# A change to a kernel

A Trainium2 kernel in raw Bass. Each change is traced through the code before it is run; then its result is given, and at the end why.

## The inputs

From the reference program:

~~~python
D_MODEL = 1024
BATCH = 1
SEQ = 256
DEPTH = 2
N_META = 16
N_EVEN = (DEPTH + 1) // 2
N_ODD = DEPTH // 2
EPS = 1e-5
D_SSD = D_MODEL // 2
SSD_HEADDIM = 64
SSD_HEADS = D_SSD // SSD_HEADDIM
SSD_GROUPS = 2
SSD_STATE = 128
SSD_CONV = 5
SSD_CHUNK = 128
SSD_CONV_DIM = D_SSD + 2 * SSD_GROUPS * SSD_STATE
D_DIFF = D_MODEL // 2
DIFF_HEADDIM = 64
DIFF_HEADS = D_DIFF // (2 * DIFF_HEADDIM)
ROPE_THETA = 500000.0
ROPE_DIM = DIFF_HEADDIM // 4
Q_BLOCK = 128
IN_AB = D_SSD + SSD_CONV_DIM + 2 * SSD_HEADS + 3 * D_DIFF
D_HYENA = D_MODEL
HYENA_SHORT = 3
HYENA_BANDS = 16
HYENA_EMB = 2 * HYENA_BANDS + 1
HYENA_FILTER_WIDTH = 64
HYENA_SHIFT = 0.05
HYENA_TARGET = 1e-2
HYENA_FAST_DECAY = 0.3
HYENA_SLOW_DECAY = 1.5
D_FF = 2816
N_EXPERTS = 8
TOP_K = 2
D_FF_EXPERT = 3584
kernel_name = 'hybrid_ssd_diffattn_hyena_moe_encoder'
F32 = jnp.float32
~~~

The reference program's inputs, by name, type and shape:

~~~text
x: float32 [1, 256, 1024]
meta_tokens: float32 [16, 1024]
norm_mix_even: float32 [1, 1024]
w_in_ab: float32 [1, 1024, 3088]
ssd_conv_w: float32 [1, 5, 1024]
ssd_conv_b: float32 [1, 1024]
ssd_a_log: float32 [1, 2, 8]
ssd_dt_bias: float32 [1, 2, 8]
ssd_d: float32 [1, 2, 8]
ssd_norm_w: float32 [1, 512]
diff_lambda: float32 [1, 4, 64]
diff_subln_w: float32 [1, 128]
w_out_ab: float32 [1, 1024, 1024]
norm_ffn_even: float32 [1, 1024]
ffn_w_gate: float32 [1, 1024, 2816]
ffn_w_up: float32 [1, 1024, 2816]
ffn_w_down: float32 [1, 2816, 1024]
norm_mix_odd: float32 [1, 1024]
hy_w_in: float32 [1, 1024, 3072]
hy_b_in: float32 [1, 3072]
hy_conv_w: float32 [1, 3, 3072]
hy_conv_b: float32 [1, 3072]
hy_f_w1: float32 [1, 33, 64]
hy_f_b1: float32 [1, 64]
hy_f_w2: float32 [1, 64, 64]
hy_f_b2: float32 [1, 64]
hy_f_w3: float32 [1, 64, 64]
hy_f_b3: float32 [1, 64]
hy_f_w4: float32 [1, 64, 2048]
hy_f_freq: float32 [1, 3, 64]
hy_skip: float32 [1, 1024]
hy_w_out: float32 [1, 1024, 1024]
hy_b_out: float32 [1, 1024]
norm_ffn_odd: float32 [1, 1024]
moe_router: float32 [1, 1024, 8]
moe_w_gate: float32 [1, 8, 1024, 3584]
moe_w_up: float32 [1, 8, 1024, 3584]
moe_w_down: float32 [1, 8, 3584, 1024]
final_norm: float32 [1024]
~~~

## The kernel

This version passes the check below. Parts that the changes do not touch are left out, as marked.

~~~python
from contextlib import ExitStack
import math
import numpy as np
import concourse.bass as bass
from concourse import mybir
F32 = mybir.dt.float32
F32R = mybir.dt.float32r
BF16 = mybir.dt.bfloat16
I32 = mybir.dt.int32
ALU = mybir.AluOpType
ACT = mybir.ActivationFunctionType
AX = mybir.AxisListType
P = 128
# ... lines 14 to 16 left out
META = 16
# ... lines 18 to 27 left out
FEXP = 3584
NE = 8
# ... lines 30 to 33 left out
CAP = 128
WIDE = 512
STAGES = FEXP // WIDE
LATER = 2 * SEQ // (CAP + 1)
# ... lines 38 to 42 left out
C_NME, C_CW, C_CB, C_SNW, C_SUB, C_NFE, C_NMO, C_BIN, C_SKIP, C_BOUT, C_A = 0, 8, 48, 56, 60, 61, 69, 77, 101, 109, 117
# ... lines 44 to 48 left out
K_AT = {}
# ... lines 50 to 55 left out
def shape_constants():
    f32 = np.float32
    c = np.zeros((P, K_ALL), f32)
    def put(name, a):
        at, n = K_AT[name]
        c[:a.shape[0], at:at + n] = a.reshape(a.shape[0], n)
# ... lines 62 to 113 left out
class Steps:
    def __init__(self, eng, chain):
        self.eng, self.chain, self.count, self.i, self.per = eng, chain, {}, None, {}
    def __call__(self, ins, sem=None):
        sem = self.chain if sem is None else sem
        ins.then_inc(sem, 1)
        n = self.count[id(sem)] = self.count.get(id(sem), 0) + 1
        self.eng.wait_ge(sem, n if self.i is None or id(sem) not in self.per else self.per[id(sem)] * self.i + n)
# ... lines 122 to 126 left out
    def end(self, times):
# ... lines 128 to 131 left out
def tile_order():
# ... lines 133 to 167 left out
    for h in range(ATT):
        add("at", 3 * h, 3)
# ... lines 170 to 182 left out
    add("down", 0, 8)
# ... lines 184 to 200 left out
ORDER = tile_order()
NUMBER = {key: n for n, key in enumerate(ORDER)}
CREDIT = {"hy": 8, "gate": 4, "up": 4}
def trunk(nc, A, out):
    ctx = ExitStack()
    with ctx:
        sems = {}
        def sem(name):
            if name not in sems:
                sems[name] = ctx.enter_context(nc.semaphore(name))
            return sems[name]
        def sb(name, shape, dt=F32):
            return ctx.enter_context(nc.sbuf_tensor(name, shape, dt))
        ps = [ctx.enter_context(nc.psum_tensor(f"ps{i}", [P, 512], F32)) for i in range(8)]
        bank = [ps[(len(ORDER) + 2 + b) % 8] for b in range(8)]
# ... lines 216 to 240 left out
        def overlay(name, at, *dims):
            with ExitStack() as early:
                if at:
                    early.enter_context(nc.sbuf_tensor(name + "_at", [P, at], F32))
                return early.enter_context(nc.sbuf_tensor(name, [P] + list(dims), F32R))
# ... lines 246 to 249 left out
        with ExitStack() as early:
            raw = early.enter_context(nc.sbuf_tensor("raw", [P, 6, 2048], F32))
        w_lo = sb("w_lo", [P, 6, 2048], F32R)
        w_hi = sb("w_hi", [P, 6, 2048], F32R)
        xg_hi = sb("xg_hi", [P, KT, CAP], F32R)
        xg_lo = sb("xg_lo", [P, KT, CAP], F32R)
        eh_hi = sb("eh_hi", [P, 4, CAP], F32R)
        eh_lo = sb("eh_lo", [P, 4, CAP], F32R)
# ... lines 258 to 261 left out
        esg = sb("esg", [P, WIDE])
        eh = sb("eh", [P, WIDE])
# ... lines 264 to 270 left out
        osb2 = raw[:, 0, :].rearrange("p (t d) -> p t d", t=2)
        def const(name, *dims):
            at, n = K_AT[name]
            a = ktab[:, at:at + n]
# ... lines 275 to 277 left out
        CK, SK, CI, SI, US, WC = const("ck", 2), const("sk", 2), const("ci", 2), const("si", 2), const("us", 2), const("wc", KT)
# ... lines 279 to 281 left out
        def area(at, a, b=None, c=None):
            n = a * (b or 1) * (c or 1)
            assert at + n <= arena_n, (at, n)
            v = arena[:, at:at + n]
# ... lines 286 to 316 left out
        KR = area(0, 2, D)
        KI = area(2048, 2, D)
        kfb = area(6144, 3, 2 * D)
        KE = area(12288, 2, D)
        KO = area(14336, 2, D)
# ... lines 322 to 368 left out
        def last_tile(n):
# ... lines 370 to 376 left out
            if n < B_HY:
                return ("down", (n - B_DN) // 2 * 2 + (n - B_DN) % 2)
# ... lines 379 to 382 left out
        moe = {n: A[n] for n in ("moe_w_gate", "moe_w_up", "moe_w_down")}
        @block.sync
        def _(sp):
            for tt in range(2):
                sp.dma_start(xtok[:, tt, :], A["x"][0, tt * P:(tt + 1) * P, :]).then_inc(sem(f"x{tt}_in"), 16)
            sp.dma_start(prow[C_NME:C_NME + KT, 0, :], A["norm_mix_even"].rearrange("e (t p) -> (e t) p", p=P)).then_inc(sem("nme_in"), 16)
            for n, (src, k) in enumerate(stream[0:2]):
                sp.dma_start(slot(n, k), src).then_inc(slot_in[n % RING], 16)
            rows = [(0, C_CW, A["ssd_conv_w"].rearrange("e k (t p) -> (e k t) p", p=P)),
# ... lines 392 to 404 left out
            for k in range(SHORT):
                rows.append((1, 24 * k, A["hy_conv_w"][0, k:k + 1, D:].rearrange("e (t p) -> (e t) p", p=P)))
                rows.append((1, 24 * k + 16, A["hy_conv_w"][0, k:k + 1, 0:D].rearrange("e (t p) -> (e t) p", p=P)))
            for which, at, src in rows:
                sp.dma_start(prow[at:at + src.shape[0], which, :], src).then_inc(sem("param_in"), 16)
            for k, name in enumerate(("hy_f_b1", "hy_f_b2", "hy_f_b3")):
                sp.dma_start(prow[k:k + 1, 2, 0:64], A[name]).then_inc(sem("param_in"), 16)
            sp.dma_start(prow[3:6, 2, 0:64], A["hy_f_freq"][0]).then_inc(sem("param_in"), 16)
            assert len(rows) + 4 == 24
            for n, (src, k) in enumerate(stream):
                if n < 2:
                    continue
                if n >= RING:
                    sp.wait_ge(sem("tile_ready"), NUMBER[last_tile(n - RING)] + 1)
                if n == B_DN + 4:
                    sp.dma_start(win, A["k_window"]).then_inc(sem("filter_in"), 16)
                    sp.wait_ge(sem("xn2_ready"), KT)
                    sp.dma_start(fw4[0:64, :], A["hy_f_w4"][0]).then_inc(sem("filter_in"), 16)
                sp.dma_start(slot(n, k), src).then_inc(slot_in[n % RING], 16)
            sp.wait_ge(sem("hyena_done"), 1)
            def load_gu(j, S, e, s, wait):
                if wait:
                    sp.wait_ge(sem("gu_used"), 4 * S + (j - 3))
                src = moe[("moe_w_gate", "moe_w_up")[j // 2]][0, bass.ds(e, 1), WIDE * (j % 2):WIDE * (j % 2) + WIDE, WIDE * s:WIDE * s + WIDE]
                dst = raw[:, j, :].rearrange("p (k n) -> p k n", k=4)
                sp.dma_start(dst, src.rearrange("e (k p) n -> p (e k) n", p=P)).then_inc(sem(f"unit_in{j}"), 16)
            def load_d(j, S, e, s, wait):
                if wait:
                    sp.wait_ge(sem("d_used"), 2 * S + (j - 1))
                src = moe["moe_w_down"][0, bass.ds(e, 1), WIDE * s + 256 * j:WIDE * s + 256 * j + 256, :]
                dst = raw[:, 4 + j, :].rearrange("p (k n) -> p k n", k=2)
                sp.dma_start(dst, src.rearrange("e (k p) n -> p (e k) n", p=P)).then_inc(sem(f"unit_in{4 + j}"), 16)
            def item(i, e, before=None):
                first = before is None
                for j in range(4):
                    load_gu(j, STAGES * i, e, 0, not first)
                for j in range(2):
                    if first:
                        load_d(j, 0, e, 0, False)
                    else:
                        load_d(j, STAGES * i - 1, before, STAGES - 1, True)
                for s in range(1, STAGES):
                    for j in range(4):
                        load_gu(j, STAGES * i + s, e, s, True)
                    for j in range(2):
                        if s > 1 or not first:
                            load_d(j, STAGES * i + (s - 1), e, s - 1, s > 1 or not first)
            item(0, 0)
            with sp.Fori(1, NE) as i:
                item(i, i, i - 1)
            sp.wait_ge(sem("later_table"), 1)
            more = sp.value_load(tab[0:1, 0:1], min_val=0, max_val=LATER)
            with sp.If(more > 0):
                with sp.Fori(0, more) as j:
                    before = sp.value_load(tab[0:1, bass.ds(j + 1, 1)], min_val=0, max_val=NE - 1)
                    e = sp.value_load(tab[0:1, bass.ds(j + 2, 1)], min_val=0, max_val=NE - 1)
# ... lines 461 to 467 stand in the diff
                    c = slice(512 * half, 512 * half + 512)
                    sp.dma_start(out[0, tt * P:(tt + 1) * P, c], osb2[:, tt, c]).then_inc(sem("out_done"), 16)
            sp.wait_ge(sem("out_done"), 64)
        @block.gpsimd
        def _(pool):
            g = Steps(pool, sem("pool_chain"))
            g(nc.gpsimd.memset(ones[:], 1.0), sem("pool_consts"))
            g(nc.gpsimd.memset(eps[:], EPS), sem("pool_consts"))
            g(nc.gpsimd.memset(xsum, 1.0), sem("pool_consts"))
            g(nc.gpsimd.memset(ind[:], 0.0))
            g(nc.gpsimd.memset(ind[:, 3:4], 1.0), sem("pool_consts"))
            pool.wait_ge(sem("table_in"), 32)
            for h in range(HEADS):
                pool.wait_ge(sem("dt_ready"), 1)
                if h >= 2:
                    pool.wait_ge(sem("m_ready"), h - 1)
                for tt, (t0, n) in enumerate(TOKS):
                    g(nc.gpsimd.tensor_scalar(W1[0:n, h % 2, tt, :], UB[0:n, tt, :], dtw[0:n, 4, 16 * tt + 8 + h:16 * tt + 9 + h],
                                              None, ALU.mult), sem("w1_ready"))
                for j in ((), (), (0,), (1,), (2,), (3,), (4,), (5, 6, 7))[h]:
                    pool.wait_ge(used("proj"), 13 + j)
                    g(nc.gpsimd.tensor_tensor(by_cos[:, j, :], qk[:, j, :], cosT, ALU.mult), sem("by_cos"))
            for lt in range(2):
                pool.wait_ge(sem("kt_scaled"), lt + 1)
                g(nc.gpsimd.tensor_tensor(KO[:, lt, :], kfb[:, lt, 0:D], kfb[:, lt, D:2 * D], ALU.subtract), sem("ko_ready"))
            g(nc.gpsimd.memset(late, 0.0))
            pool.wait_ge(sem("coef_ready"), 1)
            pool.wait_ge(sem("v_ready"), 1)
            for m in range(1, META + 1):
                c = slice(META - m, META)
                v_m = hyc[:, 8:16, META - m:META - m + 1].to_broadcast([P, KT, m])
                g(nc.gpsimd.tensor_tensor(latep[:, :, 0:m], coefn[:, :, 0:m], v_m, ALU.mult))
                g(nc.gpsimd.tensor_tensor(late[:, :, c], late[:, :, c], latep[:, :, 0:m], ALU.add), sem("late_ready") if m == META else None)
            for k in range(4):
                half, ft = k // 2, k % 2
                c = slice(512 * half, 512 * half + 512)
                pool.wait_ge(sem("prod_ready"), 4 * k + 4)
                g(nc.gpsimd.tensor_tensor(YR[:, ft, c], prod[:, 0, :], prod[:, 1, :], ALU.subtract), sem("spec_ready"))
                g(nc.gpsimd.tensor_tensor(YI[:, ft, c], prod[:, 2, :], prod[:, 3, :], ALU.add), sem("spec_ready"))
        @block.scalar
        def _(act):
# ... lines 509 to 511 left out
            def copy(group, k, dst, part=P, cols=slice(0, T), scale=1.0):
                t = ready(act, group, k)
                a(nc.scalar.activation(dst, t[0:part, cols], ACT.Copy, scale=scale), used(group))
# ... lines 515 to 521 left out
            def turned_in(k):
                t = ready(act, "xin", k)
                if k < 4:
                    tt, half = k // 2, k % 2
                    a(nc.scalar.activation(hT[:, 4 * half:4 * half + 4, META + P * tt:META + P * tt + P],
                                           t[:, :].rearrange("p (a b) -> p a b", a=4), ACT.Copy), used("xin"))
                else:
                    a(nc.scalar.activation(hT[:, :, 0:META], t[:, 0:P].rearrange("p (a b) -> p a b", a=8), ACT.Copy), used("xin"))
# ... lines 530 to 543 left out
            def parameters():
                t = ready(act, "param", 0)
                a(nc.scalar.activation(par[:, C_CW:C_A], t[:, C_CW:C_A], ACT.Copy))
                a(nc.scalar.activation(par[:, C_HCW:C_B], t[:, C_HCW:C_B], ACT.Copy))
                a(nc.scalar.activation(par[0:64, C_FV:C_FV + 6], t[0:64, C_FV:C_FV + 6], ACT.Copy), used("param"))
# ... lines 549 to 589 left out
            a(nc.scalar.activation(dtw[:, 6, 0:32], t[:, 0:32], ACT.Copy))
            a(nc.scalar.activation(dtw[0:META, 6, 32:48], t[0:META, 32:48], ACT.Copy), used("cs"))
# ... lines 592 to 596 left out
            def decay_rows(h):
                for way, dst in ((0, M[:, h % 4]), (1, RB[:, h % 2])):
# ... lines 599 to 601 left out
                    for tt, (t0, n) in enumerate(TOKS):
                        a(nc.scalar.activation(dst[0:n, tt, :], t[0:n, 0:T], ACT.Relu, scale=-1.0,
# ... lines 604 to 637 left out
            def turned_map(h):
                for kt, (k0, n) in enumerate(TOKS):
                    copy("at", 3 * h + kt, aT[0:n, h % 2, kt, :], n)
# ... lines 641 to 668 left out
            def ring_high(n, i=0, k=KT):
                act.wait_ge(slot_in[n % RING], 16 * (n // RING + 1) + 16 * i)
                nc.scalar.activation((ring_hi if n < B_HY else ring_hi2)[:, n % 2, 0:256 * k], ring[:, n % RING, 0:256 * k], ACT.Copy).then_inc(sem("ring_high"), 1)
# ... lines 672 to 682 left out
            def norm_high(first):
                for k in range(KT):
                    act.wait_ge(sem("xn_plain"), first + k + 1)
                    nc.scalar.activation(xn_hi[:, k, :], xn[:, k, :], ACT.Copy).then_inc(sem("xn_high"), 1)
# ... lines 687 to 696 left out
            with act.Fori(0, 5) as i:
# ... lines 698 to 700 left out
                a.end(5)
# ... lines 702 to 706 left out
            for d in range(8):
                if d % 2 == 0:
                    act.wait_ge(sem("half_done"), d // 2 + 1)
                else:
                    act.wait_ge(sem("tile_ready"), NUMBER[("down", d)] + 1)
                if d < 6:
                    ring_high(B_DN + d + 2, 0, 11)
                if d % 2:
                    squares("down", "squares3", d - 1)
                    squares("down", "squares3", d)
# ... lines 717 to 723 left out
            for k in range(8):
                ft, half = k // 4, k % 2
                dst = KR if k % 4 < 2 else KI
                copy("kspec", k, dst[:, ft, 512 * half:512 * half + 512], P, slice(0, 512))
# ... lines 728 to 732 left out
            def first_tap(i, b):
# ... lines 734 to 737 left out
                if isinstance(i, int):
                    column, o = (lambda at: par[:, at + j:at + j + 1]), hyc[:, j, :]
                else:
                    column, o = (lambda at: par[:, bass.ds(j + at, 1)]), hyc[:, bass.ds(j, 1), :].rearrange("p a t -> p (a t)")
                a(nc.scalar.activation(pad[:, b, 1:1 + T], ps[n % 8][:, 0:T], ACT.Identity, bias=column(C_BIN)), used("hy"))
                a(nc.scalar.activation(o, pad[:, b, 0:T], ACT.Identity, bias=column(C_HCB), scale=column(C_HCW)), sem("tap0_ready"))
            with act.Fori(0, 2) as i:
# ... lines 745 to 749 left out
                a.end(2)
# ... lines 751 to 758 left out
            def high_gu(j, S):
                act.wait_ge(sem(f"unit_in{j}"), 16 * S + 16)
                nc.scalar.activation(w_hi[:, j, :], raw[:, j, :], ACT.Copy).then_inc(sem("gu_high"), 1)
            def high_d(j, S):
                act.wait_ge(sem(f"unit_in{4 + j}"), 16 * S + 16)
                nc.scalar.activation(w_hi[:, 4 + j, :], raw[:, 4 + j, :], ACT.Copy).then_inc(sem("d_high"), 1)
# ... lines 765 to 778 left out
            def silu(S):
                act.wait_ge(sem("gu_used"), 4 * S + 2)
                nc.scalar.activation(esg[:], bank[0][:, :], ACT.Silu).then_inc(sem("sg_ready"), 1)
            def turned_high(S):
                act.wait_ge(sem("turned"), S + 1)
                nc.scalar.activation(eh_hi[:].rearrange("p a b -> p (a b)"), bank[2][:, :], ACT.Copy).then_inc(sem("eh_high"), 1)
            def gathered_high(i):
                for half in range(2):
                    act.wait_ge(sem("gather_ready"), 2 * i + half + 1)
                    nc.scalar.activation(xg_hi[:, 4 * half:4 * half + 4, :].rearrange("p a b -> p (a b)"), bank[6 + half][:, :],
                                         ACT.Copy).then_inc(sem("xg_high"), 1)
            def result_high(n):
                act.wait_ge(sem("d_used"), 2 * STAGES * n)
                for half in range(2):
                    c = slice(512 * half, 512 * half + 512)
                    nc.scalar.activation(ye_hi[:, c], bank[4 + half][:, :], ACT.Identity, scale=gslot[:, 0:1]).then_inc(sem("ye_high"), 1)
            def scatter_table(i):
                act.wait_ge(sem("sel_turned"), i + 1)
                nc.scalar.activation(SELT[:], bank[3][:, 0:SEQ], ACT.Copy).then_inc(sem("selt_ready"), 1)
                nc.scalar.activation(gslot[:], bank[3][:, SEQ:SEQ + 1], ACT.Copy).then_inc(sem("gslot_ready"), 1)
            def item(i, first=False):
                S = STAGES * i
                if not first:
                    high_gu(0, S)
                    high_gu(1, S)
                gathered_high(i)
                if not first:
                    high_gu(2, S)
                    high_gu(3, S)
                for s in range(STAGES):
                    if s == 1 and not first:
                        act.wait_ge(sem("gslot_ready"), i)
                        result_high(i)
                    if s == 4:
                        scatter_table(i)
                    if s or not first:
                        high_d(0, S + (s - 1))
                        turned_high(S + (s - 1))
                        high_d(1, S + (s - 1))
                    silu(S + s)
                    if s < STAGES - 1:
                        for j in range(4):
                            high_gu(j, S + (s + 1))
            item(0, True)
            with act.Fori(1, NE) as i:
                item(i)
            act.wait_ge(sem("later_table"), 1)
            more = act.value_load(tab[0:1, 0:1], min_val=0, max_val=LATER)
            with act.If(more > 0):
# ... lines 828 to 836 stand in the diff
            for c in range(4):
                act.wait_ge(sem("comb_used"), 4 * more + (4 * NE - 3 + c))
                k = slice(2 * c, 2 * c + 2)
                nc.scalar.activation(sq[:, k, 0:SEQ], hT[:, k, META:T], ACT.Square).then_inc(sem("final_squares"), 1)
            for tt in range(2):
                act.wait_ge(sem("final_ss"), tt + 1)
                nc.scalar.activation(rstd[:, tt:tt + 1], bank[tt][:, 0:1], ACT.Sqrt, bias=eps[:, 0:1], scale=1.0 / D).then_inc(sem("final_root"), 1)
            act.wait_ge(sem("final_rstd"), 1)
            for tt in range(2):
                act.wait_ge(sem("final_turn"), 3 + tt)
                nc.scalar.activation(osb2[:, tt, 512:1024], bank[4 + tt][:, :], ACT.Identity, scale=rstd[:, tt:tt + 1]).then_inc(sem("out_ready_act"), 1)
        @block.vector
        def _(dve):
            v = Steps(dve, sem("dve_chain"))
            V = nc.vector
            def mult_add(out_, in0, scalar, in1, s=None, op0=ALU.mult, op1=ALU.add):
                v(V.scalar_tensor_tensor(out=out_, in0=in0, scalar=scalar, in1=in1, op0=op0, op1=op1), s)
            def norm(group, col, toks=slice(0, T), s=None, weights=par):
                n = toks.stop - toks.start
                dve.wait_ge(used(group), 1)
                v(V.reciprocal(rstd[:, 0:n], rstd[:, 0:n]))
                for k in range(KT):
                    mult_add(xn[:, k, 0:n], hT[:, k, toks], par[:, col + k:col + k + 1], rstd[:, 0:n], s, ALU.mult, ALU.mult)
            def square(lo, hi, s, toks=slice(0, T)):
                v(V.tensor_tensor(sq[:, lo:hi, toks], hT[:, lo:hi, toks], hT[:, lo:hi, toks], ALU.mult), s)
            v(V.memset(xp, 0.0))
            V.memset(crd[:, 0:1], 0.0).then_inc(used("up"), CREDIT["up"])
            V.memset(crd[:, 1:2], 0.0).then_inc(sem("taps_ready"), 8)
            v(V.memset(dtw, 0.0))
            row_squares = sq[:].rearrange("p k t -> p (k t)")[:, D:2 * D]
            dve.wait_ge(sem("pool_consts"), 4)
            dve.wait_ge(sem("x1_in"), 16)
            v(V.tensor_tensor(row_squares, xtok[:, 1, :], xtok[:, 1, :], ALU.mult))
            v(V.tensor_reduce(xsum[:, 1:2], row_squares, AX.X, ALU.add), sem("x1_sum"))
            t = ready(dve, "nme", 0)
            v(V.tensor_copy(par[:, C_NME:C_NME + KT], t[:, 0:KT]), used("nme"))
            dve.wait_ge(sem("x_root"), 1)
# ... lines 874 to 910 left out
            def filter_argument(k):
# ... lines 912 to 915 left out
                v(V.tensor_scalar(x1, x1, ROUND, None, ALU.subtract))
# ... lines 917 to 959 left out
            v(V.tensor_tensor(lam[:, 4:5], lam[:, 3:4], lam[:, 2:3], ALU.subtract))
# ... lines 961 to 964 left out
            def combine(item, k, dst, exps):
# ... lines 966 to 971 left out
                mult_add(dst, pk[:, 1, :], stat[:, k1, 3:4], pk[:, 0, :], sem("a_ready"))
# ... lines 973 to 986 left out
            def softmaxes(h):
                if h >= 2:
                    dve.wait_ge(used("at"), 3 * (h - 1))
# ... lines 990 to 1016 left out
            def ring_low(n, i=0, k=KT):
# ... lines 1018 to 1020 left out
                V.tensor_tensor(ring_lo[:, n % RING, c], ring[:, n % RING, c], high.bitcast(F32), ALU.subtract).then_inc(sem("ring_split"), 1)
# ... lines 1022 to 1024 left out
            def split_norm(col, s):
                for k in range(KT + 1):
# ... lines 1027 to 1029 left out
                    if k >= 1:
                        dve.wait_ge(sem("xn_high"), KT + k)
                        V.tensor_tensor(xn_lo[:, k - 1, :], xn[:, k - 1, :], xn_hi[:, k - 1, :].bitcast(F32), ALU.subtract).then_inc(sem(s), 1)
            def weighted_low(k, col):
                dve.wait_ge(sem("xn_high"), k + 1)
                V.scalar_tensor_tensor(out=xn_lo[:, k, :], in0=hT[:, k, :], scalar=par[:, col + k:col + k + 1], in1=xn_hi[:, k, :].bitcast(F32),
                                       op0=ALU.mult, op1=ALU.subtract).then_inc(sem("xn2_ready"), 1)
# ... lines 1037 to 1055 left out
            def up(i, b):
# ... lines 1057 to 1060 left out
                hi, lo = (a[:, 4 * i + b, :] if isinstance(i, int) else a[:, bass.ds(4 * i + b, 1), :].rearrange("p a t -> p (a t)")
# ... lines 1062 to 1064 left out
                v(V.tensor_tensor(lo, h, hi.bitcast(F32), ALU.subtract), sem("ffh_ready"))
# ... lines 1066 to 1072 left out
            with dve.Fori(0, 5) as i:
# ... lines 1074 to 1076 left out
                v.end(5)
# ... lines 1078 to 1083 left out
            for d in range(8):
                if d % 2:
                    for j in (d - 1, d):
                        t = ready(dve, "down", j)
                        v(V.tensor_tensor(ffp[:, j % 2, :], t[:, 0:T], rstd[:], ALU.mult))
                        v(V.tensor_tensor(hT[:, j, :], hT[:, j, :], ffp[:, j % 2, :], ALU.add), used("down"))
# ... lines 1090 to 1121 left out
            def taps(i, b):
# ... lines 1123 to 1126 left out
                else:
                    o = hyc[:, bass.ds(j, 1), :].rearrange("p a t -> p (a t)")
                    w1, w2 = par[:, bass.ds(j + C_HCW + 24, 1)], par[:, bass.ds(j + C_HCW + 48, 1)]
# ... lines 1130 to 1133 left out
            with dve.Fori(0, 2) as i:
# ... lines 1135 to 1139 left out
                v.end(2)
# ... lines 1141 to 1165 left out
            def low_gu(j, S):
                dve.wait_ge(sem("gu_high"), 4 * S + (j + 1))
                V.tensor_tensor(w_lo[:, j, :], raw[:, j, :], w_hi[:, j, :].bitcast(F32), ALU.subtract).then_inc(sem("gu_split"), 1)
            def low_d(j, S):
                dve.wait_ge(sem("d_high"), 2 * S + (j + 1))
                V.tensor_tensor(w_lo[:, 4 + j, :], raw[:, 4 + j, :], w_hi[:, 4 + j, :].bitcast(F32), ALU.subtract).then_inc(sem("d_split"), 1)
# ... lines 1172 to 1177 left out
            def turned_rows_low(half):
                group = ("xk", "xm")[half]
                for tt in range(2):
# ... lines 1181 to 1183 left out
                    v(V.scalar_tensor_tensor(out=xtk_lo[:, tt, c], in0=t[:, :], scalar=rs[:, tt:tt + 1], in1=xtk_hi[:, tt, c].bitcast(F32),
                                             op0=ALU.mult, op1=ALU.subtract), used(group))
# ... lines 1186 to 1209 left out
            v(V.tensor_tensor(by_tok(sh), by_tok(lg), over_e(m1[:, 0:2]), ALU.subtract), sem("logit_shift"))
# ... lines 1211 to 1213 left out
            def column(table, tt, i):
                return table[:, NI * tt + i:NI * tt + i + 1] if isinstance(i, int) else table[:, bass.ds(i + NI * tt, 1)]
# ... lines 1216 to 1235 left out
            def hidden(S):
                dve.wait_ge(sem("sg_ready"), S + 1)
                dve.wait_ge(sem("gu_used"), 4 * S + 4)
                V.tensor_tensor(eh[:], esg[:], bank[1][:, :], ALU.mult).then_inc(sem("h_ready"), 1)
            def turned_low(S):
                dve.wait_ge(sem("eh_high"), S + 1)
                V.tensor_tensor(eh_lo[:].rearrange("p a b -> p (a b)"), bank[2][:, :],
                                eh_hi[:].rearrange("p a b -> p (a b)").bitcast(F32), ALU.subtract).then_inc(sem("eh_split"), 1)
            def gathered_low(i):
                for half in range(2):
                    dve.wait_ge(sem("xg_high"), 2 * i + half + 1)
                    k = slice(4 * half, 4 * half + 4)
                    V.tensor_tensor(xg_lo[:, k, :].rearrange("p a b -> p (a b)"), bank[6 + half][:, :],
                                    xg_hi[:, k, :].rearrange("p a b -> p (a b)").bitcast(F32), ALU.subtract).then_inc(sem("xg_split"), 1)
            def result_low(n):
                for half in range(2):
                    c = slice(512 * half, 512 * half + 512)
                    dve.wait_ge(sem("ye_high"), 2 * n + (half - 1))
                    V.scalar_tensor_tensor(out=ye_lo[:, c], in0=bank[4 + half][:, :], scalar=gslot[:, 0:1], in1=ye_hi[:, c].bitcast(F32),
                                           op0=ALU.mult, op1=ALU.subtract).then_inc(sem("ye_split"), 1)
            def add_result(i, c):
                dve.wait_ge(sem("comb_ready"), 4 * i - 4 + c + 1)
                V.tensor_tensor(hT[:, 2 * c:2 * c + 2, META:T], hT[:, 2 * c:2 * c + 2, META:T],
                                bank[6 + c % 2][:, :].rearrange("p (a b) -> p a b", a=2), ALU.add).then_inc(sem("comb_used"), 1)
            def later_table():
                v(V.tensor_reduce(tabf[0:1, 0:1], flag[0:1, :], AX.X, ALU.add))
                v(V.tensor_tensor_scan(nth_at, flag, flag, 0.0, ALU.add, ALU.bypass))
                v(V.tensor_tensor(nth_at, nth_at, flag, ALU.subtract))
# ... lines 1264 to 1275 left out
            def item(i, first=False):
                S = STAGES * i
                if not first:
                    low_gu(0, S)
                    hidden(S - 1)
                    low_gu(1, S)
                gathered_low(i)
                if first:
                    later_table()
                else:
                    low_gu(2, S)
                    low_gu(3, S)
                for s in range(STAGES):
                    if s == 1 and not first:
                        result_low(i)
                    if s or not first:
                        low_d(0, S + (s - 1))
                        turned_low(S + (s - 1))
                        low_d(1, S + (s - 1))
                    if s == 1 and not first:
                        add_result(i, 0)
                        add_result(i, 1)
                    if s == 5:
                        dve.wait_ge(sem("sel_turned"), i + 1)
                        select(i + 1)
                        select_gates(i + 1)
                    if s < STAGES - 1:
                        low_gu(0, S + (s + 1))
                        hidden(S + s)
                        low_gu(1, S + (s + 1))
                        if s == 1 and not first:
                            add_result(i, 2)
                            add_result(i, 3)
                        low_gu(2, S + (s + 1))
                        low_gu(3, S + (s + 1))
            item(0, True)
            with dve.Fori(1, NE) as i:
                item(i)
            more = dve.value_load(tab[0:1, 0:1], min_val=0, max_val=LATER)
            with dve.If(more > 0):
                with dve.Fori(0, more) as j:
# ... lines 1317 to 1325 stand in the diff
                dve.wait_ge(sem("comb_used"), 4 * more + (4 * NE - 3 + c))
                for k in (2 * c, 2 * c + 1):
                    V.tensor_scalar(xn[:, k, 0:SEQ], hT[:, k, META:T], par[:, C_FIN + k:C_FIN + k + 1], None, ALU.mult).then_inc(sem("final_xn"), 1)
            dve.wait_ge(sem("final_root"), 2)
            V.reciprocal(rstd[:, 0:2], rstd[:, 0:2]).then_inc(sem("final_rstd"), 1)
            dve.wait_ge(sem("final_rstd"), 1)
            for tt in range(2):
                dve.wait_ge(sem("final_turn"), tt + 1)
                V.tensor_scalar(osb2[:, tt, 0:512], bank[2 + tt][:, :], rstd[:, tt:tt + 1], None, ALU.mult).then_inc(sem("out_ready_dve"), 1)
        @block.tensor
        def _(pe):
            def open_tile(group, k):
                n = NUMBER[(group, k)]
                if n >= 8:
                    g, j = ORDER[n - 8]
                    if g == "vspec":
                        pe.wait_ge(sem("prod_ready"), 2 * j + 2)
                    else:
                        pe.wait_ge(used(g), j + 1 + CREDIT.get(g, 0))
                return ps[n % 8]
            def close(ins):
                ins.then_inc(sem("tile_ready"), 1)
            def mm(o, l, r, start=True, stop=True):
                return nc.tensor.matmul(o, l, r, start=start, stop=stop)
            def product(o, hi, lo, moving, start, stop):
                mm(o, hi, moving[0], start, False)
                mm(o, hi, moving[1], False, False)
                return mm(o, lo, moving[0], False, stop)
            def split_block(n, k=KT):
                return [a.rearrange("p (k n) -> p k n", k=k) for a in ((ring_hi if n < B_HY else ring_hi2)[:, n % 2, 0:256 * k], ring_lo[:, n % RING, 0:256 * k])]
            def turn(o, src, n=P):
                return nc.tensor.transpose(o, src, ident[0:n, 0:n])
            def arrived(n):
                pe.wait_ge(slot_in[n % RING], 16 * (n // RING + 1))
            def linear(group, j0, n, rhs, cols=T, coming=None):
                arrived(n)
                w = slot(n)
# ... lines 1363 to 1480 left out
            def turn_map(h):
                pe.wait_ge(sem("a_ready"), 3 + 2 * h)
                for kt, (k0, m) in enumerate(TOKS):
                    o = open_tile("at", 3 * h + kt)
# ... lines 1485 to 1488 left out
            def values(h):
                o = open_tile("o", h)
                pe.wait_ge(used("at"), 3 * h + 3)
# ... lines 1492 to 1531 left out
            def spread(k, rows, row, part):
                o = open_tile("nb", k)
                close(mm(o[:, 0:T], sel8[0:rows, P * row:P * row + P], csr[0:rows, part, :]))
# ... lines 1535 to 1569 left out
            def swiglu_columns(i, c, first=False):
                for part in range(2):
# ... lines 1572 to 1574 left out
                    for j in range(2):
# ... lines 1576 to 1581 left out
                        for k in range(KT):
# ... lines 1583 to 1588 left out
                            last = product(o[:, 0:T], w_hi_[:, k, m], w_lo_[:, k, m], (xn_hi[:, k, :], xn_lo[:, k, :]), k == 0, k == KT - 1)
# ... lines 1590 to 1596 left out
            for b in range(4):
                for half in range(2):
# ... lines 1599 to 1601 left out
                    if half == 0:
                        o2 = [open_tile("down", 2 * b + j) for j in range(2)]
                    for j in range(2):
                        for k in range(11):
# ... lines 1606 to 1608 left out
                            last = product(o2[j][:, 0:T], w_hi_[:, k, m], w_lo_[:, k, m], (ffh_hi[:, 11 * half + k, :], ffh_lo[:, 11 * half + k, :]),
# ... lines 1610 to 1624 left out
            for c in range(2 * KT):
                at = 2 * META * (c % KT) + META * (c // KT)
                lags = slice(HALF, T) if c < KT else slice(T, ZT)
                last = mm(o[:, at:at + META], fw4[0:64, P * c:P * c + P], fin[0:64, lags])
            close(last)
            for k in range(8):
                pe.wait_ge(sem("ke_ready" if k % 4 < 2 else "ko_ready"), 2)
                f = slice(P * (k // 4), P * (k // 4) + P)
                table, src = (CK, KE) if k % 4 < 2 else (SK, KO)
                o = open_tile("kspec", k)
                for tt in range(2):
                    last = mm(o[:, :], table[:, tt, f], src[:, tt, 512 * (k % 2):512 * (k % 2) + 512], tt == 0, tt == 1)
# ... lines 1637 to 1648 left out
            with pe.Fori(0, 3) as i:
                for b in range(4):
# ... lines 1651 to 1653 left out
                    for j in range(2):
                        pe.wait_ge(used("hy"), 8 * i + 2 * b + j + 1)
                        o = ps[(base_hy + 2 * b + j) % 8]
                        for k in range(KT):
                            m = slice(P * j, P * j + P)
                            last = product(o[:, 0:T], w_hi_[:, k, m], w_lo_[:, k, m], (xn_hi[:, k, :], xn_lo[:, k, :]), k == 0, k == KT - 1)
# ... lines 1660 to 1697 left out
                pe.wait_ge(sem("squares4"), k + 1)
                for tt in range(2):
                    last = mm(o[:, tt:tt + 1], sq[:, k, META + P * tt:META + P * tt + P], ones[:, 0:1], k + tt == 0, k + tt == KT)
                if k == KT - 1:
                    close(last)
            pe.wait_ge(sem("router_in"), 16)
            for b in range(4):
                linear("ho", 2 * b, B_HO + b, xn, SEQ, coming=sem("yh_ready") if b == 0 else None)
                if b >= 1:
                    for k in (2 * b - 2, 2 * b - 1):
                        turn_channel(k)
                if b >= 2:
                    for k in ((0, 1, 2, 3) if b == 2 else (4, 5)):
                        score_channel(k)
                        sum_channel(k)
            for k in (6, 7):
                turn_channel(k)
                score_channel(k)
                sum_channel(k)
            pe.wait_ge(sem("pick_ready"), 1)
            o = open_tile("pos", 0)
            pick = rt[:, 64:80]
            mm(o[:, 0:NE], US[:, 0, 0:P], pick[:, 0:NE])
            for st in range(2):
                mm(o[:, NE:2 * NE], US[:, st, P:2 * P], pick[:, NE * st:NE * st + NE], st == 0, st == 1)
            for st in range(2):
                last = mm(o[:, 16:24], ones[:], pick[:, NE * st:NE * st + NE], st == 0, st == 1)
            close(last)
            def gate_up(j, S):
                pe.wait_ge(sem("gu_split"), 4 * S + (j + 1))
                w = [a[:, j, :].rearrange("p (k n) -> p k n", k=4) for a in (w_hi, w_lo)]
                for k in range(4):
                    kk = 4 * (j % 2) + k
                    last = product(bank[j // 2][:, :], xg_hi[:, kk, :], xg_lo[:, kk, :], [a[:, k, :] for a in w], kk == 0, kk == KT - 1)
                last.then_inc(sem("gu_used"), 1)
            def turn_hidden(S):
                pe.wait_ge(sem("h_ready"), S + 1)
# ... lines 1735 to 1745 stand in the diff
                                           [a[:, k, 512 * half:512 * half + 512] for a in w], begin and j + k == 0, end and j + k == 2)
                    last.then_inc(sem("d_used"), 1)
            def add_result(i, c):
                if c == 0:
                    pe.wait_ge(sem("ye_split"), 2 * i)
                    pe.wait_ge(sem("selt_ready"), i)
                if c >= 2:
                    pe.wait_ge(sem("comb_used"), 4 * i - 4 + c - 1)
                for d in range(2):
                    o, cols = bank[6 + c % 2][:, SEQ * d:SEQ * d + SEQ], slice(P * (2 * c + d), P * (2 * c + d) + P)
                    mm(o, ye_hi[:, cols], SELT[:], True, False)
                    last = mm(o, ye_lo[:, cols], SELT[:], False, True)
                last.then_inc(sem("comb_ready"), 1)
            def gather(i):
                pe.wait_ge(sem("sel_ready"), 2 * i + 2)
                for d in range(KT):
                    if isinstance(i, int) and d == 4:
                        pe.wait_ge(used("xm"), 2)
                    for tt in range(2):
                        o = bank[6 + d // 4][:, CAP * (d % 4):CAP * (d % 4) + CAP]
                        mm(o, xtk_hi[:, tt, P * d:P * d + P], SEL[:, tt, :], tt == 0, False)
                        last = mm(o, xtk_lo[:, tt, P * d:P * d + P], SEL[:, tt, :], False, tt == 1)
                    if d % 4 == 3:
                        last.then_inc(sem("gather_ready"), 1)
            def turn_table(i):
                pe.wait_ge(sem("gcur_ready"), 2 * i + 2)
                for tt in range(2):
                    turn(bank[3][:, P * tt:P * tt + P], SEL[:, tt, :].bitcast(F32))
                for tt in range(2):
                    last = mm(bank[3][:, SEQ:SEQ + 1], SEL[:, tt, :].bitcast(F32), gcur[:, tt:tt + 1], tt == 0, tt == 1)
                last.then_inc(sem("sel_turned"), 1)
            def item(i, first=False):
                S = STAGES * i
                gather(i)
                if not first:
                    down(S - 2)
                pe.wait_ge(sem("xg_split"), 2 * i + 2)
                for s in range(STAGES):
                    gate_up(0, S + s)
                    if s or not first:
                        turn_hidden(S + (s - 1))
                    gate_up(1, S + s)
                    if s == 1 and not first:
                        add_result(i, 0)
                        add_result(i, 1)
                    gate_up(2, S + s)
                    gate_up(3, S + s)
                    if s == 1 and not first:
                        add_result(i, 2)
                        add_result(i, 3)
                    if s == 3:
                        turn_table(i)
                    if s == 0 and not first:
                        down(S - 1, end=True)
                    elif 0 < s < STAGES - 1:
                        down(S + (s - 1), begin=s == 1)
            pe.wait_ge(used("logit"), 1)
            pe.wait_ge(used("pos"), 1)
            pe.wait_ge(used("xk"), 2)
            item(0, True)
            with pe.Fori(1, NE) as i:
                item(i)
            pe.wait_ge(sem("later_table"), 1)
            more = pe.value_load(tab[0:1, 0:1], min_val=0, max_val=LATER)
            with pe.If(more > 0):
# ... lines 1811 to 1819 stand in the diff
            for half in range(2):
                for c in (2 * half, 2 * half + 1):
                    pe.wait_ge(sem("final_squares"), c + 1)
                    for tt in range(2):
                        for k in (2 * c, 2 * c + 1):
                            last = mm(bank[tt][:, 0:1], sq[:, k, P * tt:P * tt + P], ones[:, 0:1], k == 0, k == KT - 1)
                        if c == 3:
                            last.then_inc(sem("final_ss"), 1)
                pe.wait_ge(sem("final_xn"), 4 * half + 4)
                for tt in range(2):
                    for k in range(4):
                        last = turn(bank[2 + 2 * half + tt][:, P * k:P * k + P], xn[:, 4 * half + k, P * tt:P * tt + P])
                    last.then_inc(sem("final_turn"), 1)
_INS = ["x", "meta_tokens", "norm_mix_even", "w_in_ab", "ssd_conv_w", "ssd_conv_b", "ssd_a_log", "ssd_dt_bias", "ssd_d",
        "ssd_norm_w", "diff_lambda", "diff_subln_w", "w_out_ab", "norm_ffn_even", "ffn_w_gate", "ffn_w_up", "ffn_w_down",
        "norm_mix_odd", "hy_w_in", "hy_b_in", "hy_conv_w", "hy_conv_b", "hy_f_w1", "hy_f_b1", "hy_f_w2", "hy_f_b2",
        "hy_f_w3", "hy_f_b3", "hy_f_w4", "hy_f_freq", "hy_skip", "hy_w_out", "hy_b_out", "norm_ffn_odd", "moe_router",
        "moe_w_gate", "moe_w_up", "moe_w_down", "final_norm"]
def kernel(**inputs):
    import numpy as _np
    import concourse.bacc as _bacc
    from concourse import mybir as _mybir
    from concourse.bass_utils import run_bass_kernel_spmd as _run
    nc = _bacc.Bacc("TRN2", target_bir_lowering=False, num_devices=1)
    arrays, args = {}, {}
    given = {name: _np.ascontiguousarray(inputs[name]) for name in _INS}
    for name, a in list(given.items()) + list(shape_constants().items()):
        arrays[f"in_{name}_dram"] = a
        args[name] = nc.dram_tensor(f"in_{name}_dram", a.shape, _mybir.dt.from_np(a.dtype), kind="ExternalInput").ap()
    out = nc.dram_tensor("out_0_dram", (1, SEQ, D), _mybir.dt.float32, kind="ExternalOutput").ap()
    trunk(nc, args, out)
    r = _run(nc, [arrays], core_ids=[0])
    return r.results[0]["out_0_dram"]
~~~

## The check

Each version is built for the chip and then run in the instruction-level simulator with its race detector on. The run must end, and the outputs must be finite and agree with the reference within bounds. A version can fail by a data race, a semaphore race, a deadlock, NaN or inf, wrong values, a read of memory that it has not written, or a refusal by the build. The simulator fills memory that was never written with NaN and refuses most reads of bytes that still belong to an earlier tile.

## Change 1, to the kernel above

~~~diff
--- before.py
+++ after.py
@@ -461,7 +461,10 @@
                     item(j + NE, e, before)
             last = sp.value_load(tab[0:1, bass.ds(more + 1, 1)], min_val=0, max_val=NE - 1)
             for j in range(2):
-                load_d(j, STAGES * more + (STAGES * NE - 1), last, STAGES - 1, True)
+                sp.wait_ge(sem("gu_used"), 4 * STAGES * more + (4 * (STAGES * NE - 1) + j + 1))
+                src = moe["moe_w_down"][0, bass.ds(last, 1), WIDE * (STAGES - 1) + 256 * j:WIDE * (STAGES - 1) + 256 * j + 256, :]
+                dst = raw[:, j, :].rearrange("p (k n) -> p k n", k=2)
+                sp.dma_start(dst, src.rearrange("e (k p) n -> p (e k) n", p=P)).then_inc(sem(f"unit_in{j}"), 16)
             for half, name in enumerate(("out_ready_dve", "out_ready_act")):
                 for tt in range(2):
                     sp.wait_ge(sem(name), tt + 1)
@@ -828,9 +831,10 @@
                 with act.Fori(0, more) as j:
                     item(j + NE)
             end = STAGES * more + (STAGES * NE - 1)
-            high_d(0, end)
             turned_high(end)
-            high_d(1, end)
+            for j in range(2):
+                act.wait_ge(sem(f"unit_in{j}"), 16 * end + 32)
+                nc.scalar.activation(w_hi[:, j, :], raw[:, j, :], ACT.Copy).then_inc(sem("d_high"), 1)
             act.wait_ge(sem("gslot_ready"), more + NE)
             result_high(more + NE)
             sqrt_table()
@@ -1317,9 +1321,10 @@
                     item(j + NE)
             end = STAGES * more + (STAGES * NE - 1)
             hidden(end)
-            low_d(0, end)
             turned_low(end)
-            low_d(1, end)
+            for j in range(2):
+                dve.wait_ge(sem("d_high"), 2 * end + (j + 1))
+                V.tensor_tensor(w_lo[:, j, :], raw[:, j, :], w_hi[:, j, :].bitcast(F32), ALU.subtract).then_inc(sem("d_split"), 1)
             result_low(more + NE)
             for c in range(4):
                 add_result(more + NE, c)
@@ -1735,11 +1740,11 @@
                 for j in range(4):
                     last = turn(bank[2][:, P * j:P * j + P], eh[:, P * j:P * j + P])
                 last.then_inc(sem("turned"), 1)
-            def down(S, begin=False, end=False):
+            def down(S, begin=False, end=False, at=4):
                 pe.wait_ge(sem("eh_split"), S + 1)
                 for j in range(2):
                     pe.wait_ge(sem("d_split"), 2 * S + (j + 1))
-                    w = [a[:, 4 + j, :].rearrange("p (k n) -> p k n", k=2) for a in (w_hi, w_lo)]
+                    w = [a[:, at + j, :].rearrange("p (k n) -> p k n", k=2) for a in (w_hi, w_lo)]
                     for k in range(2):
                         for half in range(2):
                             last = product(bank[4 + half][:, :], eh_hi[:, 2 * j + k, :], eh_lo[:, 2 * j + k, :],
@@ -1811,9 +1816,9 @@
                 with pe.Fori(0, more) as j:
                     item(j + NE)
             end = STAGES * more + (STAGES * NE - 1)
+            turn_hidden(end)
             down(end - 1)
-            turn_hidden(end)
-            down(end, end=True)
+            down(end, end=True, at=0)
             i = more + NE
             for c in range(4):
                 add_result(i, c)
~~~

### Trace

**Step 1. The hunks, in order.**
- sync: the two closing `load_d` calls go. Two DMAs of the last expert's down slice now land in `raw[:, 0]` and `raw[:, 1]`, wait on `gu_used`, and raise `unit_in0`/`unit_in1` instead of `unit_in4`/`unit_in5`.
- scalar: `high_d(0, end)` and `high_d(1, end)` go. `turned_high(end)` comes first, then copies `raw[:, j]` to `w_hi[:, j]`, raising `d_high`.
- vector: `turned_low(end)` now comes first, then subtracts into `w_lo[:, j]`, raising `d_split`.
- tensor, definition: `down` takes `at=4`, choosing slots `at + j` of `w_hi`/`w_lo`.
- tensor, tail: the order was `down(end - 1)`, `turn_hidden(end)`, `down(end)`. It is now `turn_hidden(end)`, `down(end - 1)`, `down(end, at=0)`. Buffers concerned: `eh`, `bank[2]`, `eh_hi`, `eh_lo`, `w_hi`, `w_lo`, `bank[4]`, `bank[5]`.

**Step 2. The new DMA: is `raw[:, j]` free?** Take `more` = 0, NE = 8, STAGES = 3584/512 = 7, so `end` = 55. The wait is `gu_used` >= 4*55 + j + 1, which is 221 for j = 0 and 222 for j = 1. `gate_up(j, S)` raises `gu_used` once per j in order, so 221 is the completion of `gate_up(0, 55)`. That product waited on `gu_split` >= 221, raised by `low_gu(0, 55)`, the last reader of `raw[:, 0]`. `low_gu` itself waited on `gu_high`, raised by the ScalarE copy. Both readers have finished, and `w_hi[:, 0]`, `w_lo[:, 0]` have been consumed too. For j = 1 the same chain runs through 222. For `more` = 1, `end` = 62 and the wait is 28 + 220 + j + 1 = 249 + j, again 4*end + j + 1. The slot is free.

Shape: 256 rows as k = 2 by p = 128, 1024 columns each, gives 2048 per partition, which is the size of `raw[:, j]`. The expert row comes from `last`, and the offset 512*6 + 256*j ends at 3584. Within bounds.

**Step 3. The counts of `unit_in{j}`.** Stages 0 to `end` each load slot j once, giving 16*(end + 1) = 896 at `end` = 55. The extra load makes 912 = 16*55 + 32, the value ScalarE waits for. Could the extra load satisfy an earlier wait of 896 on this semaphore? It is issued only after `gu_used` 221, which follows `high_gu(0, 55)`, whose wait has then already passed. The Trainium skill's DMA page warns that two DMAs in flight sharing a semaphore can fill each other's count. Here the earlier one had fully landed, so that hazard is absent.

For `unit_in4`/`unit_in5`, the largest remaining wait is `high_d(j, end - 1)` at 16*55 = 880. Stages 0 to 54 are loaded: `item` at its last s = 6 calls `load_d(j, STAGES * i + 5, ...)`, with i = 7 giving 54. No wait lacks its increment.

**Step 4. `d_high` and `d_split`.** After stage `end - 1` each stands at 2*55 = 110. The new copies raise them to 111 and 112. DVE waits on `2 * end + (j + 1)` = 111, 112, and PE waits on `d_split` 111, 112. They match. The write to `w_hi[:, j]` follows `unit_in{j}`, hence the DMA, hence `gu_used`, hence PE's last read of that slot. `w_lo[:, j]` follows through `d_high`. Operands have the same dtypes and whole-row shapes as `high_gu`/`low_gu`, in SBUF. Later `osb2` overwrites `raw[:, 0]`, but only after `final_turn`, which lies downstream of `d_split` and the final products. All of this closes.

**Step 5. Can the reordered tail deadlock?** PE `turn_hidden(55)` needs `h_ready` 56. DVE `hidden(55)` needs `sg_ready` 56 and `gu_used` 224, both coming from work PE has already queued. ScalarE `turned_high(55)` needs `turned` 56, raised by that turn. `down(54)` needs `eh_split` 55 and `d_split` 109, 110, all raised inside the item at s = 6. The sync queue's waits are on `gu_used` only. No cycle.

**Step 6. `bank[2]` under the earlier turn.** Does `turn_hidden(55)` overwrite `bank[2]` while stage 54 is still read from it? Its wait on `h_ready` 56 comes from `hidden(55)`, which DVE queues after `turned_low(54)`. The Trainium skill says VectorE is strict FIFO, and `turned_low(54)` waited on `eh_high` 55, so ScalarE's read is past too. `bank[2]` is ordered.

**Step 7. `eh_hi` under the earlier turn.** What now keeps `turned_high(55)` away from `eh_hi` while `down(54)` reads it? The buffer is single: `eh_hi = sb("eh_hi", [P, 4, CAP], F32R)`. The writer is
`act.wait_ge(sem("turned"), S + 1)` followed by the copy of `bank[2]` into all of `eh_hi`.
The reader is `product(bank[4 + half][:, :], eh_hi[:, 2 * j + k, :], eh_lo[...], ...)` in `down`.

Steady state, stage 3 of an item: PE issues `turn_hidden(S + 2)`, then `down(S + 2)`, and only in the next stage `turn_hidden(S + 3)`. At s = 6 there is no `down`, so `down(S + 5)` is left to the next item, where `down(S - 2)` stands before `turn_hidden(S - 1)`. Thus `turned` = S + 1 always implied that the previous `down` was complete, since the matrix page of the Trainium skill says matmuls finish in program order. The old tail kept this by `down(end - 1)` preceding `turn_hidden(end)`.

Now `turn_hidden(55)` raises `turned` to 56 first, and the products of `down(54)` come after it on PE. The 24 of them (2 j, 2 k, 2 halves, 3 each) still need stage 54's `eh_hi`.

ScalarE's remaining waits: at s = 6 of the last item, `silu(55)` on `gu_used` 4*55 + 2 = 222; then `turned_high(55)` on `turned` 56. Neither is raised by `down(54)`. Its only increments, `d_used` to 109 and 110, are not waited on there. The former `high_d(0, end)` stood first and waited on `unit_in4`, itself behind `d_used`; that edge left with the removed call.

In the other direction, `down(54)` waits on `eh_split` 55 and `d_split` 109 and 110, none of them raised after `turned_high(55)`. So the write of `eh_hi` and the reads are unordered both ways.

**Step 8. `eh_lo` likewise.** `turned_low(55)` waits on `eh_high` 56 and overwrites `eh_lo`. Before it DVE ran `hidden(55)` with `gu_used` 224 and `sg_ready`. None follows `down(54)`. A second unordered pair, of the same cause. If the writes win, `down(54)` also multiplies stage 54's weights by stage 55's hidden values.

**Step 9. Weighing.** The slot reuse, counts and waits of the new loads hold. The swapped tail leaves ScalarE's write of `eh_hi` and DVE's write of `eh_lo` unordered against PE's reads in `down(end - 1)`. This is so for every value of `more`, and in time the accesses should overlap, since the turn immediately precedes those products. Wrong values would be only the consequence. The forecast is a failure reported as a data race on `eh_hi`.

Verdict before the run: it fails with a data race (chance of passing: 3 in 100).

### Result

The version failed with a data race.

~~~text
RaceCondition: Single-core race (core 0)
WRITE(eh_hi) without proper synchronization with prior op READ(eh_hi) which is PE instruction #7556, but this WRITE is only synchronized with PE instructions through #7551.
Prior Instruction I-10031 :  PE Matmult out=[dt.float32@ps1_set:[[512, 128], [1, 512]]] in=[dt.float32r@w_lo_set+8704:[[12288, 128], [1, 512]], dt.float32r@eh_hi_set:[[512, 128], [1, 128]]] start_tensor_calc=False stop_tensor_calc=False tile_size=(128, 128) tile_position=(0, 0) 
Current Instruction I-2880 : ACT Activation wait:S[turned]>=R[Activation_tmp_2877] out=[dt.float32r@eh_hi_set:[[512, 128], [1, 512]]] in=[dt.float32@ps6_set:[[512, 128], [1, 512]], 0, 1, 0] func=ActivationFunctionType.Copy  update:S[eh_high]++1
~~~

## Trying a fix

Steps 7 and 8 found it: the message's ACT write of `eh_hi`, waiting on `turned`, is `turned_high(end)`. The unfinished read, PE #7556 with `w_lo` at offset 8704, belongs to `down(end - 1)`. The repair must put that `down` ahead of `turn_hidden(end)` again.

~~~diff
--- before.py
+++ after.py
@@ -1817,6 +1817,6 @@
                     item(j + NE)
             end = STAGES * more + (STAGES * NE - 1)
+            down(end - 1)
             turn_hidden(end)
-            down(end - 1)
             down(end, end=True, at=0)
             i = more + NE
~~~

`turned` can now reach `end + 1` only after every product of `down(end - 1)`, so both `eh_hi` and, through `eh_high`, `eh_lo` are free before they are written. `down(end - 1)` waits only on splits raised inside the last item, so no cycle arises. The new loads into `raw[:, 0:2]` stay. The remaining risk is a fault hidden behind the first in the reuse of slots or `unit_in{j}`, whose counts close. Chance of passing: 93 in 100.

The patched version passed the check.

The run confirms that `down(end - 1)` ahead of the turn removes the reported race; the patched version was not run on a chip. It cures the fault and keeps the new loads into `raw[:, j]`, but gives up the early turn. The try's "must" is too strong, since the code shows another place: ScalarE could wait on `d_used` for `2 * end` before `turned_high(end)`, which would keep the turn early. That was not tried.

## Why change 1 failed

The deciding rule is in the code: no wait joins the write to the older read. The engines run independently, so nothing on a chip orders the two accesses either (not run). In the passing kernel the queue order of `down(end - 1)` before the turn supplied the missing edge, since TensorE completes its matmuls in order.

The trace in hindsight. Step 7 decided it, and its conclusion holds. Two details of it are false. Not all 24 products need `eh_hi`: `product` uses `hi` in two matmuls of three, so 16 read `eh_hi` and 8 read `eh_lo`. Its list of ScalarE's remaining waits also leaves out the one on `later_table` between the last item and the tail; `down(54)` does not raise that either.

Step 5 is false in "The sync queue's waits are on `gu_used` only": the printed queue also waits on `d_used` in `load_d`, on `later_table`, and at the end on `out_ready_dve`, `out_ready_act` and `out_done`. In the changed tail only the two new waits are on `gu_used`. The conclusion of no cycle does not suffer.

Step 8's `eh_lo` race is real in the failing code but not named by the message. The patched version orders it too, through `turned` and then `eh_high`. The message reports one race and no times, so step 9's remark on overlap in time stays open.

To carry over. When a producer's turn is moved ahead of an older consumer on the same queue, recheck every single-buffered tile that the turn's semaphore frees for rewriting: the wait may have implied that the older read was finished, and now no longer does.
